# Rescheduling the tails of the even mixer's attention: output splits of the neighbourhood pairs, PSUM placement and order of the last latent units

A Trainium2 kernel in raw Bass, reviewed for correctness before it was run.

## The reference

~~~python
import jax, jax.numpy as jnp
from jax import lax
import numpy as np
D_MODEL = 1024
BATCH = 1
SEQ = 128
DEPTH = 2
DEC_BATCH = 1
DEC_SEQ = 512
PAST_LEN = 128
GRID_W = 64
N_EVEN = (DEPTH + 1) // 2
N_ODD = DEPTH // 2
NA_HEADS = 8
NA_HEAD_DIM = 64
NA_ROWS = 8
NA_COLS = 16
MLA_HEADS = 8
MLA_Q_RANK = 384
MLA_KV_RANK = 256
MLA_NOPE_DIM = 64
MLA_ROPE_DIM = 32
MLA_V_DIM = 64
RET_HEADS = 4
RET_DK = D_MODEL // RET_HEADS
RET_DV = 2 * D_MODEL // RET_HEADS
RET_CHUNK = 128
FFN_DIM = ((8 * D_MODEL // 3 + 127) // 128) * 128
N_MOD = 9
Q_BLOCK = 128
ROPE_BASE = 10000.0
EPS = 1e-6
NA_WIDTH = NA_HEADS * NA_HEAD_DIM
MLA_OUT = MLA_HEADS * MLA_V_DIM
EVEN_IN = 3 * NA_WIDTH + MLA_Q_RANK + MLA_KV_RANK + MLA_ROPE_DIM
RET_IN = 2 * RET_HEADS * RET_DK + 3 * RET_HEADS * RET_DV
kernel_name = 'hybrid_diffusion_na_mla_retention_step'
def _rms_norm(x, g):
    xf = x.astype(jnp.float32)
    y = xf * lax.rsqrt(jnp.mean(xf * xf, axis=-1, keepdims=True) + EPS)
    return (y * g.astype(jnp.float32)).astype(x.dtype)
def _head_norm(x, dtype):
    xf = x.astype(jnp.float32)
    mu = jnp.mean(xf, axis=-1, keepdims=True)
    var = jnp.mean(jnp.square(xf - mu), axis=-1, keepdims=True)
    return ((xf - mu) * lax.rsqrt(var + EPS)).astype(dtype)
def _adaln(cvec, w, b):
    m = jax.nn.silu(cvec) @ w + b
    return m.reshape(cvec.shape[0], 1, N_MOD, D_MODEL)
def _modulate(x, mod, s, g):
    h = _rms_norm(x, g)
    return h * (1 + mod[:, :, 3 * s + 1]) + mod[:, :, 3 * s]
def _swiglu(h, w13, w2):
    a, b = jnp.split(h @ w13, 2, axis=-1)
    return (jax.nn.silu(a) * b) @ w2
def _ffn_sublayer(x, mod, s, g, w13, w2):
    return x + 0.5 * mod[:, :, 3 * s + 2] * _swiglu(_modulate(x, mod, s, g), w13, w2)
def _rope_rotate(x, pos):
    half = x.shape[-1] // 2
    inv = ROPE_BASE ** (-jnp.arange(half, dtype=jnp.float32) / half)
    ang = pos.astype(jnp.float32)[:, None] * inv[None, :]
    cos = jnp.cos(ang)[:, None, :]
    sin = jnp.sin(ang)[:, None, :]
    xf = x.astype(jnp.float32)
    x1, x2 = xf[..., :half], xf[..., half:]
    return jnp.concatenate([x1 * cos - x2 * sin, x2 * cos + x1 * sin], axis=-1).astype(x.dtype)
def _axial_rope(x):
    L = x.shape[1]
    d = x.shape[-1] // 2
    t = jnp.arange(L)
    return jnp.concatenate([_rope_rotate(x[..., :d], t // GRID_W), _rope_rotate(x[..., d:], t % GRID_W)], axis=-1)
def _blocked_attention(q, k, v, scale):
    B, Lq, H, dk = q.shape
    nb = Lq // Q_BLOCK
    qb = q.reshape(B, nb, Q_BLOCK, H, dk).transpose(1, 0, 2, 3, 4)
    def one(qblk):
        s = jnp.einsum('bqhd,bkhd->bhqk', qblk, k).astype(jnp.float32) * scale
        p = jax.nn.softmax(s, axis=-1).astype(v.dtype)
        return jnp.einsum('bhqk,bkhd->bqhd', p, v)
    out = lax.map(one, qb)
    return out.transpose(1, 0, 2, 3, 4).reshape(B, Lq, H, v.shape[-1])
def _neighbourhood_attention(q, k, v, k_ctx, v_ctx, rpb):
    B, L, H, d = q.shape
    rows = L // GRID_W
    kr = min(NA_ROWS, rows)
    kc = NA_COLS
    r = jnp.arange(rows)
    r0 = jnp.clip(r - kr // 2, 0, rows - kr)
    key_rows = r0[:, None] + jnp.arange(kr)[None, :]
    cidx = jnp.arange(GRID_W)
    c0 = jnp.clip(cidx - kc // 2, 0, GRID_W - kc)
    in_win = (cidx[None, :] >= c0[:, None]) & (cidx[None, :] < c0[:, None] + kc)
    dr = key_rows - r[:, None] + NA_ROWS - 1
    dc = jnp.clip(cidx[None, :] - cidx[:, None], -(kc - 1), kc - 1) + kc - 1
    bias = rpb[:, dr[:, None, :, None], dc[None, :, None, :]].astype(jnp.float32)
    qg = q.reshape(B, rows, GRID_W, H, d)
    kg = k.reshape(B, rows, GRID_W, H, d)[:, key_rows]
    vg = v.reshape(B, rows, GRID_W, H, d)[:, key_rows]
    scale = d ** -0.5
    s_win = jnp.einsum('brchd,brmnhd->bhrcmn', qg, kg).astype(jnp.float32) * scale + bias[None]
    s_win = jnp.where(in_win[None, None, None, :, None, :], s_win, -jnp.inf)
    s_ctx = jnp.einsum('brchd,bkhd->bhrck', qg, k_ctx).astype(jnp.float32) * scale
    nwin = kr * GRID_W
    s = jnp.concatenate([s_win.reshape(B, H, rows, GRID_W, nwin), s_ctx], axis=-1)
    p = jax.nn.softmax(s, axis=-1).astype(v.dtype)
    p_win = p[..., :nwin].reshape(B, H, rows, GRID_W, kr, GRID_W)
    out = jnp.einsum('bhrcmn,brmnhd->brchd', p_win, vg) + jnp.einsum('bhrck,bkhd->brchd', p[..., nwin:], v_ctx)
    return out.reshape(B, L, H, d)
def _even_project(h, w_in, q_norm, kv_norm, w_uq):
    B, L, _ = h.shape
    p = h @ w_in
    qa = p[..., :NA_WIDTH].reshape(B, L, NA_HEADS, NA_HEAD_DIM)
    ka = p[..., NA_WIDTH:2 * NA_WIDTH].reshape(B, L, NA_HEADS, NA_HEAD_DIM)
    va = p[..., 2 * NA_WIDTH:3 * NA_WIDTH].reshape(B, L, NA_HEADS, NA_HEAD_DIM)
    o = 3 * NA_WIDTH
    cq = p[..., o:o + MLA_Q_RANK]
    o += MLA_Q_RANK
    ckv = p[..., o:o + MLA_KV_RANK]
    o += MLA_KV_RANK
    kr = p[..., o:o + MLA_ROPE_DIM][:, :, None, :]
    qb = (_rms_norm(cq, q_norm) @ w_uq).reshape(B, L, MLA_HEADS, MLA_NOPE_DIM + MLA_ROPE_DIM)
    return qa, ka, va, qb, _rms_norm(ckv, kv_norm), kr
def _mla_keys(ckv, kr, w_ukv):
    B, L, _ = ckv.shape
    kv = (ckv @ w_ukv).reshape(B, L, MLA_HEADS, MLA_NOPE_DIM + MLA_V_DIM)
    k = jnp.concatenate([kv[..., :MLA_NOPE_DIM], jnp.broadcast_to(kr, (B, L, MLA_HEADS, MLA_ROPE_DIM)).astype(kv.dtype)], axis=-1)
    return k, kv[..., MLA_NOPE_DIM:]
def _even_mixer_context(h, w_in, q_norm, kv_norm, w_uq, w_ukv, w_out):
    B, L, _ = h.shape
    qa, ka, va, qb, ckv, kr = _even_project(h, w_in, q_norm, kv_norm, w_uq)
    oa = _blocked_attention(qa, ka, va, NA_HEAD_DIM ** -0.5)
    kb, vb = _mla_keys(ckv, kr, w_ukv)
    ob = _blocked_attention(qb, kb, vb, (MLA_NOPE_DIM + MLA_ROPE_DIM) ** -0.5)
    y = jnp.concatenate([oa.reshape(B, L, NA_WIDTH), ob.reshape(B, L, MLA_OUT)], axis=-1) @ w_out
    return y, ka, va, ckv, kr[:, :, 0]
def _even_mixer_latent(h, k_ctx, v_ctx, ckv_ctx, kr_ctx, w_in, q_norm, kv_norm, w_uq, w_ukv, rpb, w_out):
    B, L, _ = h.shape
    qa, ka, va, qb, ckv, kr = _even_project(h, w_in, q_norm, kv_norm, w_uq)
    oa = _neighbourhood_attention(qa, ka, va, k_ctx, v_ctx, rpb)
    qb = jnp.concatenate([qb[..., :MLA_NOPE_DIM], _axial_rope(qb[..., MLA_NOPE_DIM:])], axis=-1)
    kb_lat, vb_lat = _mla_keys(ckv, _axial_rope(kr), w_ukv)
    kb_ctx, vb_ctx = _mla_keys(ckv_ctx, kr_ctx[:, :, None, :], w_ukv)
    kb = jnp.concatenate([kb_ctx, kb_lat], axis=1)
    vb = jnp.concatenate([vb_ctx, vb_lat], axis=1)
    ob = _blocked_attention(qb, kb, vb, (MLA_NOPE_DIM + MLA_ROPE_DIM) ** -0.5)
    return jnp.concatenate([oa.reshape(B, L, NA_WIDTH), ob.reshape(B, L, MLA_OUT)], axis=-1) @ w_out
def _retention_chunkwise(q, k, v, log_gamma, s0):
    B, L, H, dk = q.shape
    dv = v.shape[-1]
    n = L // RET_CHUNK
    def chunks(t):
        return t.reshape(B, n, RET_CHUNK, H, t.shape[-1]).transpose(1, 0, 3, 2, 4).astype(jnp.float32)
    pos = jnp.arange(RET_CHUNK, dtype=jnp.float32)
    diff = pos[:, None] - pos[None, :]
    intra = jnp.exp(jnp.where(diff[None] >= 0, log_gamma[:, None, None] * diff[None], -jnp.inf))
    q_dec = jnp.exp(log_gamma[:, None] * (pos[None, :] + 1.0))[None, :, :, None]
    k_dec = jnp.exp(log_gamma[:, None] * (RET_CHUNK - 1.0 - pos[None, :]))[None, :, :, None]
    c_dec = jnp.exp(log_gamma * RET_CHUNK)[None, :, None, None]
    def step(S, inp):
        qi, ki, vi = inp
        a = jnp.einsum('bhid,bhjd->bhij', qi, ki) * intra
        o = jnp.einsum('bhij,bhjv->bhiv', a, vi) + jnp.einsum('bhid,bhdv->bhiv', qi, S) * q_dec
        S = S * c_dec + jnp.einsum('bhjd,bhjv->bhdv', ki * k_dec, vi)
        return S, o
    S, o = lax.scan(step, s0.astype(jnp.float32), (chunks(q), chunks(k), chunks(v)))
    return o.transpose(1, 0, 3, 2, 4).reshape(B, L, H, dv), S
def _retention_mixer(h, w_in, log_decay, w_out, s0_f, s0_b, latent):
    B, L, _ = h.shape
    nk = RET_HEADS * RET_DK
    nv = RET_HEADS * RET_DV
    p = h @ w_in
    q = p[..., :nk].reshape(B, L, RET_HEADS, RET_DK)
    k = p[..., nk:2 * nk].reshape(B, L, RET_HEADS, RET_DK) * (RET_DK ** -0.5)
    v = p[..., 2 * nk:2 * nk + nv].reshape(B, L, RET_HEADS, RET_DV)
    g_f = p[..., 2 * nk + nv:2 * nk + 2 * nv]
    g_b = p[..., 2 * nk + 2 * nv:]
    if latent:
        q = _axial_rope(q)
        k = _axial_rope(k)
    lg = -jnp.abs(log_decay.astype(jnp.float32))
    o_f, s_f = _retention_chunkwise(q, k, v, lg[0], s0_f)
    o_b, s_b = _retention_chunkwise(q[:, ::-1], k[:, ::-1], v[:, ::-1], lg[1], s0_b)
    o_b = o_b[:, ::-1]
    y = jax.nn.silu(g_f) * _head_norm(o_f, h.dtype).reshape(B, L, nv) + jax.nn.silu(g_b) * _head_norm(o_b, h.dtype).reshape(B, L, nv)
    return y @ w_out, s_f, s_b
def setup_inputs(seed: int = 0) -> dict:
    key = jax.random.key(seed)
    ks = iter(jax.random.split(key, 32))
    f32 = jnp.float32
    D = D_MODEL
    def nrm(shape, scale):
        return jax.random.normal(next(ks), shape, f32) * scale
    base_decay = jnp.log(1.0 - 2.0 ** (-5.0 - jnp.arange(RET_HEADS, dtype=f32)))
    return {
        'x_prompt': nrm((BATCH, SEQ, D), 1.0),
        'x_sample': nrm((DEC_BATCH, DEC_SEQ, D), 1.0),
        'c': nrm((DEC_BATCH, D), 1.0),
        'cache_na_k': nrm((DEC_BATCH, N_EVEN, PAST_LEN, NA_HEADS, NA_HEAD_DIM), 1.0),
        'cache_na_v': nrm((DEC_BATCH, N_EVEN, PAST_LEN, NA_HEADS, NA_HEAD_DIM), 1.0),
        'cache_mla_ckv': nrm((DEC_BATCH, N_EVEN, PAST_LEN, MLA_KV_RANK), 1.0),
        'cache_mla_krope': nrm((DEC_BATCH, N_EVEN, PAST_LEN, MLA_ROPE_DIM), 1.0),
        'state_ret': nrm((DEC_BATCH, N_ODD, 2, RET_HEADS, RET_DK, RET_DV), 0.5),
        'c_ctx': nrm((D,), 1.0),
        'norm_g': 1.0 + nrm((DEPTH, 3, D), 0.05),
        'ada_w': nrm((DEPTH, D, N_MOD * D), 0.5 * D ** -0.5),
        'ada_b': nrm((DEPTH, N_MOD * D), 0.02),
        'ffn_w13': nrm((DEPTH, 2, D, 2 * FFN_DIM), D ** -0.5),
        'ffn_w2': nrm((DEPTH, 2, FFN_DIM, D), FFN_DIM ** -0.5),
        'mix_w_in': nrm((N_EVEN, D, EVEN_IN), D ** -0.5),
        'mla_q_norm': 1.0 + nrm((N_EVEN, MLA_Q_RANK), 0.05),
        'mla_kv_norm': 1.0 + nrm((N_EVEN, MLA_KV_RANK), 0.05),
        'mla_w_uq': nrm((N_EVEN, MLA_Q_RANK, MLA_HEADS * (MLA_NOPE_DIM + MLA_ROPE_DIM)), MLA_Q_RANK ** -0.5),
        'mla_w_ukv': nrm((N_EVEN, MLA_KV_RANK, MLA_HEADS * (MLA_NOPE_DIM + MLA_V_DIM)), MLA_KV_RANK ** -0.5),
        'na_rpb': nrm((N_EVEN, NA_HEADS, 2 * NA_ROWS - 1, 2 * NA_COLS - 1), 0.05),
        'mix_w_out': nrm((N_EVEN, NA_WIDTH + MLA_OUT, D), (NA_WIDTH + MLA_OUT) ** -0.5),
        'ret_w_in': nrm((N_ODD, D, RET_IN), D ** -0.5),
        'ret_log_decay': base_decay[None, None, :] * (1.0 + nrm((N_ODD, 2, RET_HEADS), 0.1)),
        'ret_w_out': nrm((N_ODD, RET_HEADS * RET_DV, D), (RET_HEADS * RET_DV) ** -0.5),
        'final_norm_g': 1.0 + nrm((D,), 0.05),
    }
def reference(x_prompt, x_sample, c, cache_na_k, cache_na_v, cache_mla_ckv, cache_mla_krope, state_ret,
              c_ctx, norm_g, ada_w, ada_b, ffn_w13, ffn_w2, mix_w_in, mla_q_norm, mla_kv_norm, mla_w_uq,
              mla_w_ukv, na_rpb, mix_w_out, ret_w_in, ret_log_decay, ret_w_out, final_norm_g):
    xp, xs = x_prompt, x_sample
    new_k, new_v, new_ckv, new_kr, new_ret = [], [], [], [], []
    for l in range(DEPTH):
        mp = _adaln(c_ctx[None, :], ada_w[l], ada_b[l])
        ms = _adaln(c, ada_w[l], ada_b[l])
        xp = _ffn_sublayer(xp, mp, 0, norm_g[l, 0], ffn_w13[l, 0], ffn_w2[l, 0])
        xs = _ffn_sublayer(xs, ms, 0, norm_g[l, 0], ffn_w13[l, 0], ffn_w2[l, 0])
        hp = _modulate(xp, mp, 1, norm_g[l, 1])
        hs = _modulate(xs, ms, 1, norm_g[l, 1])
        i = l // 2
        if l % 2 == 0:
            yp, ka, va, ckv, kr = _even_mixer_context(hp, mix_w_in[i], mla_q_norm[i], mla_kv_norm[i],
                                                      mla_w_uq[i], mla_w_ukv[i], mix_w_out[i])
            new_k.append(ka)
            new_v.append(va)
            new_ckv.append(ckv)
            new_kr.append(kr)
            ys = _even_mixer_latent(hs, cache_na_k[:, i], cache_na_v[:, i], cache_mla_ckv[:, i],
                                    cache_mla_krope[:, i], mix_w_in[i], mla_q_norm[i], mla_kv_norm[i],
                                    mla_w_uq[i], mla_w_ukv[i], na_rpb[i], mix_w_out[i])
        else:
            zeros = jnp.zeros((xp.shape[0], RET_HEADS, RET_DK, RET_DV), jnp.float32)
            yp, s_f, s_b = _retention_mixer(hp, ret_w_in[i], ret_log_decay[i], ret_w_out[i], zeros, zeros, False)
            new_ret.append(jnp.stack([s_f, s_b], axis=1).astype(x_prompt.dtype))
            ys, _, _ = _retention_mixer(hs, ret_w_in[i], ret_log_decay[i], ret_w_out[i],
                                        state_ret[:, i, 0], state_ret[:, i, 1], True)
        xp = xp + mp[:, :, 5] * yp
        xs = xs + ms[:, :, 5] * ys
        xp = _ffn_sublayer(xp, mp, 2, norm_g[l, 2], ffn_w13[l, 1], ffn_w2[l, 1])
        xs = _ffn_sublayer(xs, ms, 2, norm_g[l, 2], ffn_w13[l, 1], ffn_w2[l, 1])
    y_prompt = _rms_norm(xp, final_norm_g)
    y_sample = _rms_norm(xs, final_norm_g)
    new_na_k = jnp.stack(new_k, axis=1)
    new_na_v = jnp.stack(new_v, axis=1)
    new_mla_ckv = jnp.stack(new_ckv, axis=1)
    new_mla_krope = jnp.stack(new_kr, axis=1)
    new_state_ret = jnp.stack(new_ret, axis=1)
    return (y_prompt, y_sample, new_na_k, new_na_v, new_mla_ckv, new_mla_krope, new_state_ret)
_drawn_inputs = setup_inputs
def setup_inputs(seed=0):
    import zlib
    import numpy as np
    out = dict(_drawn_inputs(seed))
    spreads = {}
    factors = {'cache_na_k': 3.336,
     'cache_mla_ckv': 6.46,
     'cache_mla_krope': 8.0,
     'mla_q_norm': 8.0,
     'na_rpb': 64.0}
    for name, (base, spread) in spreads.items():
        noise = np.random.default_rng([zlib.crc32(name.encode()), seed]).standard_normal(out[name].shape)
        drawn = base * np.exp(spread * noise) if base else spread * noise
        out[name] = __import__('jax').numpy.asarray(drawn.astype(out[name].dtype))
    for name, factor in factors.items():
        out[name] = (out[name] * factor).astype(out[name].dtype)
    return out
~~~

## The kernel before

This version passed the check below.

Parts that the change does not touch are left out, as marked.

~~~python
import math
from contextlib import ExitStack
import numpy as np
import concourse.bass as bass
from concourse import mybir
D = 1024
P = 128
KD = D // P
NCTX, NLAT, PAST = 128, 512, 128
T = NCTX + NLAT
HT = T // 2
NT = T // P
GRID_W = 64
ROWS = NLAT // GRID_W
NAH, NAD, NA_ROWS, NA_COLS = 8, 64, 8, 16
MLH, QR, KVR, NOPE, ROPE, VD = 8, 384, 256, 64, 32, 64
RH, DK, DV = 4, 256, 512
F = 2816
FT = F // P
ROUNDS = (6, 6, 6, 4)
LAST = len(ROUNDS) - 1
NMOD = 9
EPS = 1e-6
RING = 4
LEAD = 2
BW = 1024
F0 = [sum(ROUNDS[:r]) for r in range(len(ROUNDS))]
PER = [BW // (nf * P) for nf in ROUNDS]
RB = [2 * F0[r] + sum(KD // per for per in PER[:r]) for r in range(len(ROUNDS))]
FFN_BLOCKS = 2 * FT + sum(KD // per for per in PER)
CLASSIC = (4, 2, 2, 2)
T_PAIR = (1, 0, 0, 0)
EM_BLOCKS = 31
RET_HEAD_BLOCKS = 20
ADA1 = 2 * KD
ADA_VECS = 2 * NMOD
FIRST_BANK = [5, 0, 7]
PLAIN = 4
ADA_UP = [[2, 1, 2, 0, 0, 1, 0, 1, 0, 1, 0, 2, 0, 1, 0, 1, 0, 1, 0, 1, 0, 0],
          [0, 0, 0, 0, 1, 1, 0, 1, 0, 1, 0, 0, 0, 1, 0, 1, 0, 0, 0, 1, 0, 0], [0] * FT, [0] * FT]
ADA_GATE = [2, 2, 0, 0]
ADA_DN = [[6, 6, 6, 2], [6, 6, 6, 1], [6, 6, 4, 0], [0] * 4]
ADA_FFN = [sum(ADA_UP[q]) + ADA_GATE[q] + sum(ADA_DN[q]) for q in range(4)]
ADA_EM = 16
ADA_AT = [0, ADA_FFN[0] + ADA_EM, ADA_FFN[0] + ADA_EM + ADA_FFN[1]]
ADA_RET = ADA_AT[2] + ADA_FFN[2]
FFN_AT = [0, FFN_BLOCKS + EM_BLOCKS, 2 * FFN_BLOCKS + EM_BLOCKS,
          3 * FFN_BLOCKS + EM_BLOCKS + RH * RET_HEAD_BLOCKS]
EM_AT = FFN_BLOCKS
RET_AT = 3 * FFN_BLOCKS + EM_BLOCKS
NBLOCKS = 4 * FFN_BLOCKS + EM_BLOCKS + RH * RET_HEAD_BLOCKS
NFFN = len(FFN_AT)
FFN_AT.append(NBLOCKS)
EM_PAIR = [0, 1, 3, 2, 0] + [(e - 4) % 3 for e in range(5, 14)]
V_BANK = [2, 3, 4, 5, 6]
NA_WINDOW = {1: (0, 192), 2: (64, 256), 3: (192, 256), 4: (320, 192)}
NA_CHUNKS = {1: [(0, 0), (64, 6), (192, 4)], 2: [(0, 1), (128, 2), (256, 4)],
             3: [(0, 2), (128, 3), (256, 4)], 4: [(0, 7), (64, 5), (192, 4)]}
NA_BIAS = {1: 0, 2: 320, 3: 320, 4: 704}
NA_BIAS_COLS = 1024
NA_SPAN = 256
RET_KT = [(0, 1, 2), (3, 4), (), ()]
RET_PAIRS = [0, 2, 3, 1]
RET_AT_TILES = [(), (0,), (1, 2, 3, 4), ()]
# ... lines 65 to 75 left out
HEADS = [Head(hd) for hd in range(RH)]
MH = [5, 3, 3, 3, 3, 3, 3]
ST = 80
NS = HT // ST
SQ_DONE = [sum(MH[n] + 2 * (KD - MH[n]) for n in range(nn)) for nn in range(8)]
SQ_ADDS = [sum(MH[n] - 1 + 2 * (KD - MH[n]) for n in range(nn)) for nn in range(8)]
X_H0 = [0] + [sum(KD - MH[n] for n in range(1, nn)) for nn in range(1, 8)]
DN = [0] + [sum(KD - MH[n] + 3 for n in range(1, nn)) for nn in range(1, 8)]
# ... lines 84 to 95 left out
NORM_BEFORE = [0, 2, 3, 5]
FFN_X = [0, 48, 80, 144]
EM_X, RET_X = 32, 112
# ... lines 99 to 147 left out
NEG = -1.0e30
# ... lines 149 to 162 left out
def build(nc, a):
    fp32, f32r = mybir.dt.float32, mybir.dt.float32r
    ALU, ACT, AX = mybir.AluOpType, mybir.ActivationFunctionType, mybir.AxisListType
    ctx = ExitStack()
    with ctx:
# ... lines 168 to 315 left out
        ps = ctx.enter_context(nc.psum_tensor("ps", [P, 8, 512], fp32))
        def pair(i, half=HT):
            return bank2(i)[:, 512 - half:512 + half]
        def pair_half(i, k, half=HT):
            return ps[:, 2 * i, 512 - half:512] if k == 0 else ps[:, 2 * i + 1, 0:half]
        def bank2(i):
            return ps[:, 2 * i:2 * i + 2, :].rearrange("p b c -> p (b c)")
        names = {}
        def sem(name):
            names[name] = ctx.enter_context(nc.semaphore(name))
# ... lines 326 to 364 left out
        s_mm, s_neg, s_exp, s_p = sem("s_mm"), sem("s_neg"), sem("s_exp"), sem("s_p")
        t_mm, t_ev, pv_mm = sem("t_mm"), sem("t_ev"), sem("pv_mm")
        cx_mm, cx_neg, cx_exp, cx_p = sem("cx_mm"), sem("cx_neg"), sem("cx_exp"), sem("cx_p")
        cx_t, cx_ev, cx_pv, cx_low = sem("cx_t"), sem("cx_ev"), sem("cx_pv"), sem("cx_low")
        o_hi, o_lo = sem("o_hi"), sem("o_lo")
        rows_ld = [sem("rows_ld0"), sem("rows_ld1")]
        bias_rdy, pad_done = sem("bias_rdy"), sem("pad_done")
# ... lines 372 to 386 left out
        SLOTS, AFTER, SHIFT = [], [], [0]
# ... lines 388 to 392 left out
        ORDER = stream_order()
        PLACE = {item: i for i, item in enumerate(ORDER)}
# ... lines 395 to 420 left out
        def wait_slot(engine, q, key):
            kind, *user = AFTER[q][key]
            if kind == "block":
                engine.wait_ge(wt_free, done(user[0]))
            elif user[1] < 5:
                engine.wait_ge(left_free, 5 * user[0] + user[1] + 1)
            else:
                engine.wait_ge(wt_free, done(user[2] + user[1] - 5))
        def left(q, f, m, part):
            at = SLOTS[q][product(q, f, m)]
            return w2[:, at // 2, part, at % 2 * 512:at % 2 * 512 + 512]
        def left_value(q, f, m):
            at = SLOTS[q][product(q, f, m)]
            return w2s[:, at // 2, 1, at % 2 * 512:at % 2 * 512 + 512]
        def quarter(n, half):
            return raw_of("w", n)[:, half * 512:half * 512 + 512]
        def t_part(v, i):
            return e2[:, v, :, i, :]
        def t_value(v):
            return e2s[:, v, :, 1, :]
        def t_first(q):
            return 4 * sum(c < FT for c in CLASSIC[:q])
        def h_value(h, k):
            if h == 0:
                return e2s[:, 2, k, 1, :] if k < 4 else tscr[:, k - 4, :]
            return e2s[:, k // 4, k % 4, 1, :]
        def first_landed(b):
            return ada1_load[b if b < 2 else b // 2 + 1]
        def keys_of(b, na):
            return P if b == 0 else NA_WINDOW[b][1] + PAST if na else T
        def score_bank(g):
            return ps[:, g % 4, :] if g < NU else bank2(g % 2)
        def buffer_of(g):
            return g % 4 if g < NU else g % 3
        def turned(g):
            return ps[:, 4 + g % 2, :] if g < NU else bank2(2)
        UNITS = [(2 * p + v, b) for p in range(NAH // 2) for b in (1, 2, 3, 4, 0) for v in range(2)]
        NU = len(UNITS)
        UNITS += [(2 * p + v, b) for p in range(MLH // 2) for b in (1, 2, 3, 4) for v in range(2)]
        NL = len(UNITS) - NU
        last_out = ps[:, 0, :]
        def pt_cols(g):
            return slice(g % 4 * P, (g % 4 + 1) * P)
        def cx_cols(p):
            return slice(4 + 2 * (p % 2), 6 + 2 * (p % 2))
        STEPS = [(0, 0, False, True), (0, 1, False, True)]
        for c in range(4):
            STEPS += [(1 + c, 0, True, c < 3), (4 - c, 1, True, c < 3)]
        NSTEP = len(STEPS)
        Y_ORDER = sorted(((t, max(i for i, st in enumerate(STEPS) if st[0] == t)) for t in range(NT)),
                         key=lambda y: y[1])
        U_STEPS = [i for i, s in enumerate(STEPS) if s[3]]
        @block.sync
        def _(sp):
            sp.dma_start(cc, a["cc"]).then_inc(cc_ld, 16)
            for b in range(2):
                sp.dma_start(ada1f[:, b, :], a["ada"][b]).then_inc(first_landed(b), 16)
            def first_pair(b):
                sp.dma_start(ada1[b // 2], a["ada"][b:b + 2].rearrange("b p c -> p b c")).then_inc(first_landed(b), 16)
            for b in (4, 6):
                first_pair(b)
            for dst, name in ((ident, "ident"), (ones, "ones"), (adab.rearrange("p v m -> p (v m)"), "adab"),
                              (gcol.rearrange("p n m -> p (n m)"), "gcol"), (mhalf, "mhalf")):
                sp.dma_start(dst, a[name]).then_inc(const_ld, 16)
            for b in (8, 12, 14):
                first_pair(b)
            for i, (kind, n) in enumerate(ORDER):
                if i == RING:
                    for dst, name in ((rope_mla, "rope_mla"), (colmask, "colmask"),
                                      (rope_ret.rearrange("p a c -> p (a c)"), "rope_ret"), (gq, "gq")):
                        sp.dma_start(dst, a[name]).then_inc(late_ld, 16)
# ... lines 492 to 511 left out
        def _(pool):
# ... lines 513 to 624 left out
            pool.dma_start(rope_mla[64:128], a["rope_rows"]).then_inc(rope_ld, 16)
            pool.wait_ge(s_mm, NU + NL)
            row_load(crow)
            norm_pow(2)
# ... lines 629 to 682 left out
        def _(act):
# ... lines 684 to 711 left out
            def norm_sq(k, nn, ready, h=None):
                if not nn:
                    act.wait_ge(x_ld[k // 2], 16)
                elif h == 0:
                    act.wait_ge(x_h0, X_H0[nn] + k - MH[nn] + 1)
                else:
                    act.wait_ge(x_upd, ready + k + 1)
                if k >= 3:
                    act.wait_ge(sq_add, summed(nn, k - 2, h or 0))
                elif nn:
                    act.wait_ge(st_mm, 2 * nn)
                dst, src = tmp_q[:, sq_slot(k), :], (x_cols if nn < 2 else x)[:, k, :]
# ... lines 724 to 777 left out
            def first_pairs(q, r, u):
# ... lines 779 to 782 left out
                if last:
                    split_in(q, d)
                    split_in(q, d + 1)
                elif seven:
                    for m in range(4):
                        left_high(q, f + 1, n + 2, m)
# ... lines 789 to 814 left out
                if last:
                    split_in(q, d + 2)
                    split_in(q, d + 3)
                elif seven:
                    left_high(q, f + 1, n + 2, 5)
                    left_high(q, f + 1, n + 2, 6)
# ... lines 821 to 893 left out
            NORM_LS = [(0, 1), (1, 0), (1, 1), (None, None)]
            NORM_AFTER = [1, 3, 4, 6]
# ... lines 896 to 907 left out
            act.wait_ge(ada_op, 2 * KD)
            act.activation(acc[0:2, 0, :], bank2(0)[0:2, :], ACT.Copy).then_inc(ada_rowc, 1)
            for i in range(KD - PLAIN):
                act.wait_ge(first_landed(KD + PLAIN + i), 16)
# ... lines 912 to 987 left out
            def pt_evac(g, na):
# ... lines 989 to 993 left out
                act.activation(pt[:, 0:n, pt_cols(g)],
                               turned(g)[:, 0:n * P].rearrange("p (k q) -> p k q", k=n), ACT.Copy).then_inc(t_ev, 1)
            def ctx_exp(p):
                act.wait_ge(cx_neg, p + 1)
# ... lines 998 to 1004 left out
            def ctx_evac(p):
# ... lines 1006 to 1008 left out
                act.activation(pt_ctx, ps[:, 7, P:3 * P], ACT.Copy).then_inc(cx_ev, 1)
            def o_lat(p, cols=slice(0, NLAT), src=ps[:, 6, :]):
                act.activation(lat_of(g2[:, p, 0, :])[:, cols], src[:, cols], ACT.Copy).then_inc(o_hi, 1)
            def o_ctx(p):
                act.activation(ctx_of(g2[:, p, 0, :]), ps[:, 7, 0:P], ACT.Copy).then_inc(o_hi, 1)
            exp_unit(0, True)
            exp_unit(1, True)
# ... lines 1016 to 1094 left out
            o_ctx(3)
            act.wait_ge(pv_mm, NU + NL - 2)
            o_lat(3, slice(0, 3 * P))
            pt_evac(NU + NL - 1, False)
            act.wait_ge(pv_mm, NU + NL)
            o_lat(3, slice(3 * P, NLAT), last_out)
            for j in range(4):
# ... lines 1102 to 1148 left out
            for hd in range(RH):
                H = HEADS[hd]
# ... lines 1151 to 1183 left out
                for j in range(4):
                    act.wait_ge(r_yt, 4 * hd + j + 1)
                    act.activation(lat_of(g2[:, j, 0, :]), ps[:, 4 + j, :], ACT.Copy).then_inc(o_hi, 1)
                for j in range(4):
                    if hd < RH - 1 or j < 3:
# ... lines 1189 to 1199 left out
        def _(dve):
# ... lines 1201 to 1374 left out
            def first_pairs(q, r, u):
# ... lines 1376 to 1379 left out
                if last:
                    split(d)
                    split(d + 1)
                elif seven:
                    left_low(q, f + 1, n + 2, 0)
                    left_first_sum(q, f + 1, n + 2)
# ... lines 1386 to 1413 left out
                if last:
                    split(d + 2)
                    split(d + 3)
                elif seven:
                    left_low(q, f + 1, n + 2, 5)
                    left_low(q, f + 1, n + 2, 6)
# ... lines 1420 to 1506 left out
            def ffn(q, l, s):
                nn, n0, xb = NORM_AFTER[q], down_block(q, LAST, 0), FFN_X[q] + 8 * LAST
                for r, nf in enumerate(ROUNDS):
# ... lines 1510 to 1521 left out
                    for m in range(KD):
# ... lines 1523 to 1525 left out
                        if m < 4:
                            split(d + 4)
                        elif nxt[1] < CLASSIC[q]:
                            if m < 6:
                                split(nxt[2] + m - 4)
                        elif m == 4:
                            left_low(*nxt, 0)
                            left_first_sum(*nxt)
                        elif m == 5:
                            left_second_sum(*nxt)
                            left_fourth_sum(*nxt)
                            left_low(*nxt, 1)
                            left_low(*nxt, 2)
                        elif m == 6:
                            left_third_sum(*nxt)
                            left_low(*nxt, 3)
# ... lines 1542 to 1571 left out
            NORM_AFTER = [1, 3, 4, 6]
            NORM_LS = [(0, 1), (1, 0), (1, 1)]
# ... lines 1574 to 1685 left out
            def scores(g, na):
# ... lines 1687 to 1691 left out
                if na and b:
# ... lines 1693 to 1696 left out
                    dve.tensor_tensor_reduce(sbs[c][:, 0:nk], src[:, 0:nk], bias[h % 4][:, at:at + nk], -1.0, -NEG,
                                             ALU.add, ALU.min, nm).then_inc(s_neg, 1)
                elif na:
                    dve.tensor_reduce(nm, src[:, 0:P], AX.X, ALU.max, negate=True).then_inc(s_neg, 1)
                else:
                    dve.tensor_reduce(nm, src[:, 0:keys_of(b, na)], AX.X, ALU.max, negate=True).then_inc(s_neg, 1)
            def normalise(g):
                h, b = UNITS[g]
                nk = keys_of(b, g < NU)
# ... lines 1706 to 1714 left out
            def ctx_normalise(p):
# ... lines 1716 to 1719 left out
                dve.tensor_tensor(both, both, rinv[:, c].rearrange("p (v o) -> p v o", o=1).to_broadcast([P, 2, P]),
                                  ALU.mult).then_inc(cx_p, 1)
            def o_lat(p, cols=slice(0, NLAT), src=ps[:, 6, :]):
                return dve.tensor_tensor(lat_of(g2[:, p, 1, :])[:, cols], src[:, cols],
                                         lat_of(g2[:, p, 0, :])[:, cols].bitcast(fp32), ALU.subtract)
            def o_ctx(p):
                return dve.tensor_tensor(ctx_of(g2[:, p, 1, :]), ps[:, 7, 0:P],
                                         ctx_of(g2[:, p, 0, :]).bitcast(fp32), ALU.subtract)
            scores(0, True)
            scores(1, True)
            latent_lo(3)
            latent_lo(4)
            dve.wait_ge(em_kr, 1)
            normalise(0)
            normalise(1)
            low, high = slice(0, 64), slice(64, P)
            def v_rows(tile, to, t, rows=slice(0, P)):
                return dve.tensor_copy(va_na[tile][to], ps[rows, V_BANK[t], :])
            dve.wait_ge(v_mm, 4)
            v_rows(2, high, 3, low)
            v_rows(3, low, 3, high)
            v_rows(7, low, 3, high).then_inc(v_odd, 1)
            dve.wait_ge(wt_free, done(n0 + 17))
            v_rows(5, slice(0, P), 4)
            v_rows(3, high, 4, low).then_inc(v_odd, 1)
            scores(2, True)
            scores(3, True)
            for g in range(2, NU):
                if g + 2 < NU:
                    scores(g + 2, True)
                if g % 10 == 4 and g > 4:
                    dve.wait_ge(o_hi, 2 * (g // 10 - 1) + 2)
                    o_ctx(g // 10 - 1).then_inc(o_lo, 1)
                normalise(g)
                if g % 10 == 2 and g > 2:
                    dve.wait_ge(o_hi, 2 * (g // 10 - 1) + 1)
                    o_lat(g // 10 - 1)
            dve.wait_ge(o_hi, 7)
            o_lat(3)
            dve.wait_ge(o_hi, 8)
            o_ctx(3).then_inc(o_lo, 1)
            dve.wait_ge(ada_ev, 6)
            for j in range(4):
                split(n0 + 18 + j + LEAD)
                dve.wait_ge(wt_free, done(n0 + 18 + j))
                for m in (2 * j, 2 * j + 1):
                    add_by_rows(m, (m + 1) % 4, mod[:, 5], EM_X + m + 1)
            split(n0 + 22 + LEAD)
            dve.wait_ge(em_ld4, 32)
            dve.wait_ge(out_done, 16 * 6)
            for h in range(MLH):
                dve.tensor_copy(lat_of(kb[h][64:96, PAST:]), rope_mla[0:32])
                dve.tensor_copy(ctx_of(kb[h][64:96, PAST:]), rope_mla[32:64, 0:P]).then_inc(kb_rope, 1)
            dve.wait_ge(rope_ld, 16)
            for p in range(4):
                split(n0 + 23 + p + LEAD)
                for hh in range(2):
                    h = 2 * p + hh
                    dve.wait_ge(mp_mm, h + 1)
                    pq = pair((3 * p + hh) % 4)
                    if h:
                        dve.wait_ge(q_rope, h)
                    dve.tensor_tensor(rope_tmp[64:96], lat_of(pq[96:128]), rope_mla[96:128], ALU.mult)
                    link(dve.tensor_tensor(lat_of(qb[64:96, h, :]), lat_of(pq[64:96]), rope_mla[64:96], ALU.mult))
                    dve.tensor_scalar(ctx_of(qb[64:96, h, :]), ctx_of(pq[64:96]), (NOPE + ROPE) ** -0.5, None, ALU.mult)
                    dve.tensor_tensor(lat_of(qb[64:96, h, :]), lat_of(qb[64:96, h, :]), rope_tmp[64:96], ALU.add
                                      ).then_inc(q_rope, 1)
                    if p == 3:
                        scores(NU + hh, False)
            for l in range(NL):
                p, i = divmod(l, 8)
                if 1 < l + 1 < NL:
                    scores(NU + l + 1, False)
                normalise(NU + l)
                if i == 2:
                    ctx_scores(p)
                if i == 4:
                    ctx_normalise(p)
                if i == 0 and p:
                    dve.wait_ge(o_hi, 8 + 2 * p - 1)
                    o_ctx(p - 1).then_inc(cx_low, 1)
                if i == 1 and p:
                    dve.wait_ge(o_hi, 8 + 2 * p)
                    o_lat(p - 1).then_inc(o_lo, 1)
            dve.wait_ge(o_hi, 15)
            o_ctx(3)
            dve.wait_ge(o_hi, 16)
            o_lat(3, slice(0, 3 * P))
            dve.wait_ge(o_hi, 17)
            o_lat(3, slice(3 * P, NLAT), last_out).then_inc(o_lo, 1)
            last_projection(2, n0, n0 + 27, mod[:, 5], EM_X + 8, 0, 2)
            ffn(1, 0, 2)
# ... lines 1812 to 1846 left out
            for hd in range(RH):
                H = HEADS[hd]
# ... lines 1849 to 1869 left out
                for i, (t, s, reads, makes) in enumerate(STEPS):
# ... lines 1871 to 1878 left out
                    if makes:
                        uu = bank2(2 * (i % 2))
                        dve.wait_ge(r_umm, 8 * hd + i + 1)
                        if not reads:
# ... lines 1883 to 1906 left out
                for j in range(4):
                    dve.wait_ge(o_hi, 17 + 4 * hd + j + 1)
                    dve.tensor_tensor(lat_of(g2[:, j, 1, :]), ps[:, 4 + j, :],
                                      lat_of(g2[:, j, 0, :]).bitcast(fp32), ALU.subtract).then_inc(o_lo, 1)
# ... lines 1911 to 1923 left out
        def _(pe):
# ... lines 1925 to 1973 left out
            def halves(ns, prs, nn):
                def highs(h, k):
                    pe.wait_ge(h_hi, chunk(nn, h, k))
                    for n, pr in zip(ns, prs):
                        for wi in range(2):
                            pe.matmul(pair_half(pr, h), w2[:, slot_of(n), wi, k * P:(k + 1) * P],
                                      half_of(h2[:, k, 0, :], h), start=(k == 0 and wi == 0), stop=False)
                def rests(h, k):
                    low_done(pe, nn, h, k)
                    for n, pr in zip(ns, prs):
                        mm = pe.matmul(pair_half(pr, h), w2[:, slot_of(n), 0, k * P:(k + 1) * P],
                                       half_of(h2[:, k, 1, :], h), start=False, stop=(k == KD - 1))
                        if h and k == KD - 1:
                            mm.then_inc(wt_free, 1)
# ... lines 1988 to 2010 left out
            def seven_products(q, r, u):
# ... lines 2012 to 2033 left out
                pe.wait_ge(p_copied, 2 * sg + 2)
                multiply(3, 2, lambda k, ri: h2[:, 4 + k, ri, HT:T], False)
                multiply(4, 3, t_of(2), True)
                multiply(5, 0, lambda k, ri: h2[:, 4 + k, ri, 0:HT], False)
                pe.wait_ge(v_done, sg + 1)
                if first:
                    pe.wait_ge(t_lo, q + 1)
                multiply(6, 3, lambda k, ri: h2[:, k, ri, HT:T], False)
            def down_part(q, r, m, pr, k0, k1, h0=0, h1=2):
                nf, n = ROUNDS[r], down_block(q, r, m)
# ... lines 2044 to 2060 left out
            def ffn(q, nn):
# ... lines 2062 to 2091 left out
                for h in range(2):
                    for m in range(MH[nn], KD):
                        if h == 0:
# ... lines 2095 to 2097 left out
                            else:
                                pe.wait_ge(x_h0, X_H0[nn] + m - 2 - MH[nn])
                        elif m >= MH[nn] + 3:
                            pe.wait_ge(x_upd, xb + m - 2)
                        mm = down_part(q, LAST, m, m % 3, 0, nf, h, h + 1)
                        mm.then_inc(wt_free if h and m % 2 else dn_half, 1)
                        if h and m == 5:
                            half_sum(nn, 0)
                        elif h and m == KD - 2:
                            half_rb(nn, 0)
                if q == 3:
                    half_sum(6, 1)
                    half_rb(6, 1)
            NORM_AFTER = [1, 3, 4, 6]
# ... lines 2112 to 2132 left out
            for k in range(PLAIN):
                pe.wait_ge(first_landed(KD + k), 16)
                for c in range(2):
                    mm = pe.matmul(ps[0:4, 2 + c, :], sc4p[:, k, :], ada1f[:, KD + k, c * 512:(c + 1) * 512],
                                   start=(k == 0), stop=False)
                mm.then_inc(ada_op, 2)
                if k == 0:
# ... lines 2140 to 2143 left out
            for k in range(PLAIN, KD):
                pe.wait_ge(sh_lo, k - PLAIN + 1)
                for part in (shh, shl):
                    for c in range(2):
                        mm = pe.matmul(ps[0:4, 2 + c, :], sc4[:, k, :], part[:, k - PLAIN, c * 512:(c + 1) * 512],
                                       start=False, stop=(k == KD - 1 and part is shl))
                mm.then_inc(ada_op, 2)
            pe.wait_ge(sel_done, 1)
# ... lines 2152 to 2193 left out
                lhs = tok_tile(qb[0:NOPE + ROPE, h, :], b)
                k = kb[h][0:NOPE + ROPE, :]
                sc_out = score_bank(g)
                pe.matmul(sc_out[:, 0:NLAT], lhs, lat_of(k[:, PAST:]), start=True, stop=True)
                pe.matmul(sc_out[:, NLAT:T], lhs, k[:, 0:PAST], start=True, stop=True).then_inc(s_mm, 1)
            def pair_scores(g):
                h, b = UNITS[g]
                if g >= 4:
                    pe.wait_ge(s_neg if UNITS[g - 4][1] else s_exp, g - 2)
                rows_of = [slice(64 * v, 64 * v + 64) for v in range(2)]
                lhs = [tok_tile(qa[h // 2][r], b) for r in rows_of]
                keys = [ka[r, h // 2, :] for r in rows_of]
                if b:
                    w0, nw = NA_WINDOW[b]
                    for v in range(2):
                        pe.matmul(score_bank(g + v)[:, 0:nw], lhs[v], lat_of(keys[v][:, PAST:])[:, w0:w0 + nw],
                                  start=True, stop=True)
                    for v in range(2):
                        pe.matmul(score_bank(g + v)[:, nw:nw + PAST], lhs[v], keys[v][:, 0:PAST],
                                  start=True, stop=True).then_inc(s_mm, 1)
                else:
                    for v in range(2):
                        pe.matmul(score_bank(g + v)[:, 0:P], lhs[v], ctx_of(keys[v][:, PAST:]),
                                  start=True, stop=True).then_inc(s_mm, 1)
            def weight_mm(g, na):
                h, b = UNITS[g]
                pe.wait_ge(s_p, g + 1)
                if na and g >= 2:
                    pe.wait_ge(t_ev, g - 1)
                elif not na:
                    pe.wait_ge(t_ev, g)
                src = sbs[buffer_of(g)]
                at = [0] if b == 0 else [c[0] for c in NA_CHUNKS[b]] if na else [kt * P for kt in range(5)]
                for kt, c in enumerate(at):
                    mm = pe.transpose(turned(g)[:, kt * P:(kt + 1) * P], src[:, c:c + P], ident)
                mm.then_inc(t_mm, 1)
            def ctx_score_mm(p):
                if p:
                    pe.wait_ge(cx_low, p)
                for v in range(2):
                    mm = pe.matmul(ps[:, 7, (1 + v) * P:(2 + v) * P], ctx_of(qb[0:NOPE + ROPE, 2 * p + v, :]),
                                   ctx_of(kb[2 * p + v][0:NOPE + ROPE, PAST:]), start=True, stop=True)
                mm.then_inc(cx_mm, 1)
            def ctx_weight_mm(p):
                pe.wait_ge(cx_p, p + 1)
                for v in range(2):
                    mm = pe.transpose(ps[:, 7, (1 + v) * P:(2 + v) * P], sb3[:, v * P:(v + 1) * P], ident)
                mm.then_inc(cx_t, 1)
            def ctx_value_mm(p):
                pe.wait_ge(cx_ev, p + 1)
                for v in range(2):
                    mm = pe.matmul(ps[64 * v:64 * v + 64, 7, 0:P], va[:, 5, (2 * p + v) * 64:(2 * p + v) * 64 + 64],
                                   pt_ctx[:, v * P:(v + 1) * P], start=True, stop=True)
                mm.then_inc(cx_pv, 1)
            def pair_values(g, na):
                h, b = UNITS[g]
                pe.wait_ge(t_ev, g + 2)
                if b == 1 and g >= 10:
                    pe.wait_ge(o_lo, g // 10 if na else 4 + (g - NU) // 8)
                if na:
                    keys = NA_CHUNKS[b] if b else [(0, None)]
# ... lines 2255 to 2258 left out
                for kt, tile in enumerate(tiles):
                    for v in range(2):
                        bank = last_out if g == NU + NL - 2 else ps[:, 6, :]
                        out = bank[64 * v:64 * v + 64, (b - 1) * P:b * P] if b else ps[64 * v:64 * v + 64, 7, 0:P]
                        mm = pe.matmul(out, tile[:, (h + v) * 64:(h + v) * 64 + 64], pt[:, kt, pt_cols(g + v)],
                                       start=(kt == 0), stop=(kt == last))
                        if kt == last:
                            mm.then_inc(pv_mm, 1)
            def attend_pairs():
                pe.wait_ge(v_ev, 2)
                pair_scores(2)
                for g in range(0, NU, 2):
                    if g + 4 < NU:
                        pair_scores(g + 4)
                    if g == 0:
                        pe.wait_ge(v_ev, 3)
                        pe.wait_ge(v_odd, 1)
                    if g % 10 == 4:
                        pair_values(g - 4, True)
                    weight_mm(g, True)
                    weight_mm(g + 1, True)
                    if g == 2:
                        pe.wait_ge(v_ev, 3)
                        pe.wait_ge(v_odd, 2)
                    if g and g % 10 != 2:
                        pair_values(g - 2, True)
                pair_values(NU - 2, True)
            def latent_attention():
                for l in range(NL):
                    g = NU + l
                    p, i = divmod(l, 8)
                    if l + 2 < NL:
                        score_mm(g + 2)
                    if l == 0:
                        pe.wait_ge(mq_ev, MLH)
                        pe.wait_ge(q_rope, MLH)
                    elif i in (0, 4, 6):
                        pair_values(g - 2, False)
                    elif i == 2:
                        if p == 0:
                            pe.wait_ge(mk_ev, MLH)
                        ctx_score_mm(p)
                    elif i == 3:
                        pair_values(g - 3, False)
                    elif i == 5:
                        ctx_weight_mm(p)
                    elif i == 7:
                        ctx_value_mm(p)
                    weight_mm(g, False)
                pair_values(NU + NL - 2, False)
            def v_wait(t):
                pe.wait_ge(em_ev, 12 if t < 2 else 13)
                if V_BANK[t] >= 6:
                    pe.wait_ge(c_n, 5)
            def first_scores(u):
                if u == 2:
                    pe.wait_ge(em_kr, 1)
                    pe.wait_ge(em_ld, 16)
                    pe.wait_ge(pad_done, 1)
                    pair_scores(0)
            tok_tiles(n0 + 14, 4, of_h, KD, range(NT), lambda t: V_BANK[t], v_wait, after=first_scores, tile_done=v_mm)
            pe.wait_ge(em_ld3, 16)
            attend_pairs()
            def out_proj(n, xb, lag, lo, pairs=None, before_last_pair=None):
                for j in range(4):
                    have(n + j)
                    for v in range(2):
                        m = 2 * j + v
                        if m >= lag:
                            pe.wait_ge(x_upd, xb + m - lag + 1)
                        if m == 3 and before_last_pair is not None:
                            before_last_pair()
                        pr = pairs[m % lag] if pairs is not None else (m + 1) % lag
                        mm = ch_tile(n + j, pr, of_g, kts=4, base=v * 4 * P, free=False, start_wait=(
                            lambda k: pe.wait_ge(o_lo, lo + k + 1)) if m == 0 else None)
                    mm.then_inc(wt_free, 1)
            def last_out_proj(n, xb, lo, nn):
                for m in range(MH[nn]):
                    j, v = divmod(m, 2)
                    have(n + j)
                    if m >= 3:
                        pe.wait_ge(x_upd, xb + m - 2)
                    mm = ch_tile(n + j, (m + 1) % 3, of_g, kts=4, base=v * 4 * P, free=False, start_wait=(
                        lambda k: pe.wait_ge(o_lo, lo + k + 1)) if m == 0 else None)
                    if m:
                        mm.then_inc(wt_free if v else dn_half, 1)
                for h in range(2):
                    for m in range(MH[nn], KD):
                        j, v = divmod(m, 2)
                        if h == 0:
# ... lines 2349 to 2351 left out
                            else:
                                pe.wait_ge(x_h0, X_H0[nn] + m - 2 - MH[nn])
                        elif m >= MH[nn] + 3:
                            pe.wait_ge(x_upd, xb + m - 2)
                        mm = half_tile(slot_of(n + j), (m + 1) % 3, of_g, h, 4, v * 4 * P)
                        mm.then_inc(wt_free if h and v else dn_half, 1)
                        if h and m == 5:
                            half_sum(nn, 0)
                        elif h and m == KD - 2:
                            half_rb(nn, 0)
            out_proj(n0 + 18, EM_X, 4, 0)
# ... lines 2363 to 2369 left out
            for p in range(4):
                n = n0 + 23 + p
                have(n)
                for c in range(3 * p, 3 * p + 3):
                    if c == 0:
                        pe.wait_ge(x_upd, EM_X + 8)
                    elif c < 4:
                        pe.wait_ge(vb_ev, 2 * c)
                    if c >= 4:
# ... lines 2379 to 2384 left out
                    if c % 3 < 2:
                        ch_tile(n, c % 4, lambda k, ri: cq2[:, k, ri, :], kts=3, base=c % 3 * 3 * P, free=False
                                ).then_inc(mp_mm, 1)
                    else:
# ... lines 2389 to 2406 left out
            for hd in range(RH):
                H = HEADS[hd]
# ... lines 2409 to 2433 left out
                def gf_wait(t):
                    if t >= 3:
                        pe.wait_ge(r_ev, 15 * hd + t - 2)
                    elif hd:
                        pe.wait_ge(x_upd, RET_X + 8 * (hd - 1) + (7, 8, 8)[t])
                    else:
# ... lines 2440 to 2455 left out
                for i, (t, s, reads, makes) in enumerate(STEPS):
                    g = NSTEP * hd + i
                    ob = 3 - i % 2
                    if i >= 2:
                        pe.wait_ge(r_on, g - 1)
                    elif i == 1:
                        pe.wait_ge(r_ev, 15 * hd + 10 + H.gb_banks.index(2) + 1)
                    pe.wait_ge(r_atev, NT * (hd + 1))
# ... lines 2464 to 2477 left out
                    if reads:
# ... lines 2479 to 2482 left out
                        for d in range(2):
                            mm = pe.matmul(ps[:, ob, :], rqd[:, nq % 4, d, :], rst[:, s, d * DV:(d + 1) * DV],
                                           start=False, stop=(d == 1))
                        nq += 1
                        mm.then_inc(r_omm, 1)
# ... lines 2488 to 2593 left out
def shape_constants():
# ... lines 2595 to 2601 left out
    ang = np.concatenate([np.tile(angles(p, ROPE // 4), (2, 1)) for p in (rows, cols)])
# ... lines 2603 to 2646 left out
def kernel(**inputs):
# ... lines 2648 to 2677 left out
    a = {k: nc.dram_tensor("in_" + k, v.shape, mybir.dt.from_np(v.dtype), kind="ExternalInput").ap()
         for k, v in arrays.items()}
    for k, shape in outs.items():
        a[k] = nc.dram_tensor("out_" + k, shape, mybir.dt.float32, kind="ExternalOutput").ap()
# ... lines 2682 to 2693 left out
~~~

## The change

The change shortens two stalls in the attention phases. The next-to-last latent unit transposes its weights into the score banks it has just vacated, so its transpose no longer waits for the previous unit's evacuation and can be issued ahead of the preceding value products. The last pair's value output moves to another bank to match. In the neighbourhood phase, the vector engine computes the low parts of a finished head pair together, right after one normalisation, and so signals `o_lo` sooner.

~~~diff
--- before.py
+++ after.py
@@ -452,14 +452,14 @@
             return ps[:, g % 4, :] if g < NU else bank2(g % 2)
         def buffer_of(g):
             return g % 4 if g < NU else g % 3
         def turned(g):
-            return ps[:, 4 + g % 2, :] if g < NU else bank2(2)
+            return ps[:, 4 + g % 2, :] if g < NU else bank2(0 if g == NU + NL - 2 else 2)
         UNITS = [(2 * p + v, b) for p in range(NAH // 2) for b in (1, 2, 3, 4, 0) for v in range(2)]
         NU = len(UNITS)
         UNITS += [(2 * p + v, b) for p in range(MLH // 2) for b in (1, 2, 3, 4) for v in range(2)]
         NL = len(UNITS) - NU
-        last_out = ps[:, 0, :]
+        last_out = ps[:, 3, :]
         def pt_cols(g):
             return slice(g % 4 * P, (g % 4 + 1) * P)
         def cx_cols(p):
             return slice(4 + 2 * (p % 2), 6 + 2 * (p % 2))
@@ -1746,15 +1746,14 @@
             scores(3, True)
             for g in range(2, NU):
                 if g + 2 < NU:
                     scores(g + 2, True)
-                if g % 10 == 4 and g > 4:
+                normalise(g)
+                if g % 10 == 3 and g > 3:
+                    dve.wait_ge(o_hi, 2 * (g // 10 - 1) + 1)
+                    o_lat(g // 10 - 1)
                     dve.wait_ge(o_hi, 2 * (g // 10 - 1) + 2)
                     o_ctx(g // 10 - 1).then_inc(o_lo, 1)
-                normalise(g)
-                if g % 10 == 2 and g > 2:
-                    dve.wait_ge(o_hi, 2 * (g // 10 - 1) + 1)
-                    o_lat(g // 10 - 1)
             dve.wait_ge(o_hi, 7)
             o_lat(3)
             dve.wait_ge(o_hi, 8)
             o_ctx(3).then_inc(o_lo, 1)
@@ -2220,9 +2219,9 @@
                 pe.wait_ge(s_p, g + 1)
                 if na and g >= 2:
                     pe.wait_ge(t_ev, g - 1)
                 elif not na:
-                    pe.wait_ge(t_ev, g)
+                    pe.wait_ge(t_ev, g - 1 if g >= NU + NL - 2 else g)
                 src = sbs[buffer_of(g)]
                 at = [0] if b == 0 else [c[0] for c in NA_CHUNKS[b]] if na else [kt * P for kt in range(5)]
                 for kt, c in enumerate(at):
                     mm = pe.transpose(turned(g)[:, kt * P:(kt + 1) * P], src[:, c:c + P], ident)
@@ -2288,8 +2287,10 @@
                     g = NU + l
                     p, i = divmod(l, 8)
                     if l + 2 < NL:
                         score_mm(g + 2)
+                    elif i == 6:
+                        weight_mm(g, False)
                     if l == 0:
                         pe.wait_ge(mq_ev, MLH)
                         pe.wait_ge(q_rope, MLH)
                     elif i in (0, 4, 6):
@@ -2303,9 +2304,10 @@
                     elif i == 5:
                         ctx_weight_mm(p)
                     elif i == 7:
                         ctx_value_mm(p)
-                    weight_mm(g, False)
+                    if l != NL - 2:
+                        weight_mm(g, False)
                 pair_values(NU + NL - 2, False)
             def v_wait(t):
                 pe.wait_ge(em_ev, 12 if t < 2 else 13)
                 if V_BANK[t] >= 6:
~~~

## The check

The check is the build for the chip, then a run in the instruction-level simulator with its race detector on. The run must end, and the outputs must be finite and agree with the reference within bounds. The ways it can end:

A. it passes
B. a data race: two accesses to the same memory (SBUF, PSUM or DRAM) that nothing orders, a PSUM bank conflict among them
C. a semaphore race: a wait that different increments can meet, or an increment or clear that is not ordered with a wait and can change what the wait sees
D. deadlock or hang: instructions wait on each other for ever, whether the build finds the cycle, the simulator stops, or the run times out
E. NaN or inf turns up in an output or on the way
F. wrong values: finite, but they differ from the reference by more than the check allows
G. a read of memory that was never written or still holds another tile's data, or an access out of bounds
H. the build refuses the kernel: no space, an operand or instruction that the hardware rules do not allow, or a check of the builder such as low-precision accumulation
I. the chip stops the program with an error

## The review, before the run

Numbers: `NU` = 40, `NL` = 32, so the latent units are 40 to 71. The special unit `NU + NL - 2` is 70.

**Transpose of unit 70 into banks 0 and 1.** Its scores lie in `bank2(70 % 2)`, the same banks. `weight_mm(70)` waits `s_p` >= 71. Normalisation of 70 follows its exponential, which is the last reader of those scores. `pt_evac` reads through the shared `turned(g)`, so both sides agree. Safe.

**Relaxed `t_ev` waits.** Unit 70 waits for 69, and it no longer touches banks 4 and 5. Unit 71 waits for 70, meaning unit 69 has left banks 4 and 5. Exact.

**PE order.** At l = 30 the `elif i == 6` branch issues `weight_mm(70)` once, and `if l != NL - 2` skips the second call. `t_mm` still rises in unit order. `pair_values(68)` needs `t_ev` >= 70, which is unit 69's evacuation. Nothing visible that feeds `s_p` = 71 needs the value products of 68. No cycle seen.

**Neighbourhood splits.** The new branch runs at g = 13, 23 and 33, plus the tail, so `o_lo` still reaches 4. The increment follows both low-part reads. `pair_values(10)` waits `o_lo` >= 1, so banks 6 and 7 are still protected. The `o_hi` >= 2 wait now precedes `scores(16)`. That would hang if ACT ran the exponential of 16 before `o_ctx(0)`. The ACT loop is not shown, but the product needed, `pair_values(8)`, is issued right after `weight_mm(11)`. A small deadlock risk remains.

**`last_out` moved from bank 0 to bank 3.** This place deserves the least trust.
- Writer: `pair_values(70)`, after `t_ev` >= 72. The scores of 71 in banks 2 and 3 are dead by then, so the write itself is safe.
- Readers: ACT's `o_lat(3, slice(3 * P, NLAT), last_out)` after `pv_mm` >= 72, then DVE's after `o_hi` >= 17. Both read bank 3, columns 384 to 511, on all partitions.
- Next writer: `last_out_proj`, whose m = 0 uses pair `(m + 1) % 3` = 1, which is banks 2 and 3. Its second half is `ps[:, 3, 0:320]`.

The only visible ordering is `pe.wait_ge(o_lo, lo + k + 1)`, taken per k. Four increments come from the neighbourhood phase, so `lo` should be 4. The first three k steps then need 5, 6 and 7. DVE reaches 7 at l = 25, long before the end. Only k = 3 needs 8, the increment attached to DVE's read of `last_out`.

PE therefore leaves `pair_values(70)` and can write k = 0, 1 and 2 into bank 3 at once. Meanwhile ACT, and then DVE, read the same bank. Nothing orders those accesses.

The columns are disjoint (0 to 319 against 384 to 511), so values would survive a purely byte-level model. The Trainium skill's "PSUM — Partial Sum Buffer" says a TensorE write alongside a ScalarE or VectorE access in the same bank and 32-partition quadrant is a collision even at disjoint columns. The kernel respects this elsewhere: `ctx_score_mm` waits `cx_low` before writing columns 128 to 383 of bank 7, while the earlier reader uses columns 0 to 127.

With the old bank 0, the early m = 0 work in banks 2 and 3 did not meet `last_out`. Pair 0 is first written at m = 2, behind the k = 3 wait of m = 0. That protection is gone. Three k steps of 320-column products in two halves outlast the semaphore hop to ACT, so the accesses also overlap in time.

**Other checks.** Pair 2 (m = 1) follows the evacuation of 71. Pair 0 (m = 2) follows the evacuation of 70. The early `start` clears written-bits in bank 3, but no accumulation there is still open. Shapes, dtypes and numerics are unchanged, and no uninitialised read appears.

Chances: A 13%, B 74%, C 2%, D 7%, E 0.5%, F 2%, G 1%, H 0.3%, I 0.2%.

Forecast: B.

## The result

The version failed with a data race.

~~~text
PsumBankConflict: PSUM bank conflict (core 0): Activation READ(ps) and the earlier PE WRITE(ps) both use PSUM bank 3, partitions 0-31, and nothing orders them: the earlier instruction is PE instruction #4975 and engine Activation is only synchronized with PE instructions through #4957. Two engines may not access one 2048-byte PSUM bank within the same 32-partition quadrant at the same time, reads included and whether or not their bytes overlap (here partitions 0-127 on PE and 0-127 on Activation): the bank is one single-ported RAM per partition and the hardware does not arbitrate. On trn2 the NEFF runs to completion and NRT reports TRAINIUM_NC_ERROR_TYPE_PSUM_COLLISION (NRT_EXEC_COMPLETED_WITH_ERR, code 1004), a colliding read can return corrupted data and a colliding Activation or DVE write is mostly dropped; measured for every pairing of a PE write, an Activation read or write and a DVE read or write in one block, clean across quadrants and across banks. Order the two with a semaphore wait, or put them on different banks. (neuron-cc's scheduler fences such pairs, in a pass concourse does not run; Tile serializes the accesses to each PSUM bank.)
Prior Instruction I-21346 :  PE Matmult out=[dt.float32@ps_set+1536:[[4096, 128], [1, 320]]] in=[dt.float32r@g2_89_set+2880:[[7680, 128], [1, 320]], dt.float32r@w2_55_set+5376:[[8192, 128], [1, 128]]] start_tensor_calc=False stop_tensor_calc=False tile_size=(128, 128) tile_position=(0, 0) 
Current Instruction I-4076 : ACT Activation wait:S[pv_mm]>=72 out=[dt.float32r@g2_89_set+4352:[[7680, 128], [1, 128]]] in=[dt.float32@ps_set+1920:[[4096, 128], [1, 128]], 0, 1, 0] func=ActivationFunctionType.Copy  update:S[o_hi]++1
~~~

## The repair

A later version passed the same check. Against the failing version:

~~~diff
--- before.py
+++ after.py
@@ -452,19 +452,19 @@
             return ps[:, g % 4, :] if g < NU else bank2(g % 2)
         def buffer_of(g):
             return g % 4 if g < NU else g % 3
         def turned(g):
             return ps[:, 4 + g % 2, :] if g < NU else bank2(0 if g == NU + NL - 2 else 2)
         UNITS = [(2 * p + v, b) for p in range(NAH // 2) for b in (1, 2, 3, 4, 0) for v in range(2)]
         NU = len(UNITS)
         UNITS += [(2 * p + v, b) for p in range(MLH // 2) for b in (1, 2, 3, 4) for v in range(2)]
         NL = len(UNITS) - NU
-        last_out = ps[:, 3, :]
+        last_out = ps[:, 0, :]
         def pt_cols(g):
             return slice(g % 4 * P, (g % 4 + 1) * P)
         def cx_cols(p):
             return slice(4 + 2 * (p % 2), 6 + 2 * (p % 2))
         STEPS = [(0, 0, False, True), (0, 1, False, True)]
         for c in range(4):
             STEPS += [(1 + c, 0, True, c < 3), (4 - c, 1, True, c < 3)]
         NSTEP = len(STEPS)
         Y_ORDER = sorted(((t, max(i for i, st in enumerate(STEPS) if st[0] == t)) for t in range(NT)),
~~~

## Why

**The fault.** The line `last_out = ps[:, 3, :]` moved the last pair's value output into a bank that the next matmul phase writes first.

`pair_values(NU + NL - 2, False)` handles units 70 and 71, with `NU` = 40 and `NL` = 32. Those units have b = 4, so their product goes to columns 384 to 511 of `last_out`. Two engines then read it. ACT runs `o_lat(3, slice(3 * P, NLAT), last_out)` after `act.wait_ge(pv_mm, NU + NL)`. DVE runs its own `o_lat` after `dve.wait_ge(o_hi, 17)`, and that read raises `o_lo`.

The PE does not stop after the value product. `last_out_proj` takes pair `(m + 1) % 3`, so m = 0 uses pair 1, which is banks 2 and 3. Its second half is `ps[:, 3, 0:320]`. The only visible hold tied to those readers is `pe.wait_ge(o_lo, lo + k + 1)`.

The counts are these. Four increments of `o_lo` come from the neighbourhood phase. Three come at l = 9, 17 and 25 of the latent loop, and the eighth is on DVE's read of `last_out`. With `lo` = 4 (the call is left out), steps k = 0, 1 and 2 need 5, 6 and 7, which are reached well before the end. Only k = 3 waits for the readers.

**The message agrees.**
- The PE output `ps_set+1536` with 320 columns is bank 3 (3 × 512), columns 0 to 319.
- Its moving operand `g2_89_set+2880` is 2 × 1280 + 320. With 640 columns per high or low part, that is k = 2, high part, second half.
- The ACT input `ps_set+1920` is bank 3, column 384, and carries `wait:S[pv_mm]>=72`.
- ACT is synchronised through PE #4957 and the write is #4975, 18 instructions later. Eighteen is three k steps of six products. That fits a PE running until the k = 3 wait, but `ch_tile` is left out, so the count is an inference.

DVE's read of the same columns is equally unordered with those early writes. The tool stopped at ACT's read.

**The repair.** Its one changed line is `last_out = ps[:, 0, :]`. Bank 0 is next written by pair 0, at m = 2. In PE order that comes after m = 0's k = 3 wait for `o_lo` = 8, and so after both readers. The early writes of m = 0 still go to banks 2 and 3, where the scores of unit 71 are already dead.

Bank 0 is also free when the value product arrives, although `turned(70)` now lies in banks 0 and 1. `pair_values` begins with `pe.wait_ge(t_ev, g + 2)`, which is 72 here, and the evacuation of unit 70 is the 71st. The move to bank 3 was therefore not needed for safety.

This is a cure. The accesses go to different banks, and the first reuse of bank 0 is ordered by a semaphore.

**Lines that have nothing to do with it.** The repair keeps the new `turned`, the relaxed `t_ev` wait, the earlier `weight_mm` at l = 30 and the regrouped neighbourhood splits, and it passes. None of them is the fault.

**Not settled.** Whether the accesses would overlap in time on a chip is not shown. The tool reports missing order, not measured overlap. Keeping bank 3 with a wait for `o_lo` = 8 before m = 0 would also order them (not run), at the cost of the early start.

## On a chip

It can do harm on a chip whenever the early products overlap ACT's or DVE's read: the Trainium skill's "PSUM — Partial Sum Buffer" says that two engines in one bank and 32-partition quadrant at the same time collide even on disjoint columns, with status 1004 and mostly wrong data in the colliding read. That they overlap in time in this kernel is likely from the code, since the PE goes straight on, but no chip run is shown.

## The review in hindsight

The review was right in letter, place and mechanism. The deciding step was to look past the value product to the next writer of the new bank: "whose m = 0 uses pair `(m + 1) % 3` = 1, which is banks 2 and 3". It then counted `o_lo` per k step and found "Only k = 3 needs 8". The tool's message shows the k = 2 product of that second half against ACT's read, as this predicts.

One real flaw is small. "Three k steps of 320-column products in two halves outlast the semaphore hop to ACT, so the accesses also overlap in time" has no numbers behind it, and nothing shown measures either length. The race follows from the missing order alone.

The review did not ask whether bank 0 would still have been safe beside the new `turned(70)`. The `t_ev` wait in `pair_values` answers that and points to the repair.

## What to carry to other kernels

When a PSUM output moves to another bank, find the next writer of the new bank in the following phase, and check that its first write waits for every reader of the moved output. A wait spread over the k steps of an accumulation protects the bank only from the step whose count covers those readers; earlier steps already write the bank. Count by bank and 32-partition quadrant, because disjoint columns do not help.
